# A change to a kernel

A Trainium2 kernel in raw Bass. Each change is traced through the code before it is run; then its result is given, and at the end why.

## The inputs

From the reference program:

~~~python
D_MODEL = 1024
BATCH = 1
SEQ = 512
DEPTH = 2
DEC_BATCH = 8
DEC_SEQ = 1
PAST_LEN = 4096
PAGE_SIZE = 128
N_MIXERS = 2
N_ML = (DEPTH + 1) // 2
N_GD = DEPTH // 2
N_MEM = 256
D_FF = 2816
FFN_RES = 0.5
EPS = 1e-6
ML_HEADS = 4
ML_DV = D_MODEL // ML_HEADS
ML_DQK = ML_DV // 2
ML_CHUNK = 64
ML_PROJ = 2 * ML_HEADS * ML_DQK + 2 * D_MODEL + 2 * ML_HEADS
GD_HEADS = 8
GD_DK = 128
GD_DV = D_MODEL // GD_HEADS
GD_CONV = 4
GD_CHUNK = 64
GD_QKV = 2 * GD_HEADS * GD_DK + GD_HEADS * GD_DV
GD_PROJ = GD_QKV + GD_HEADS * GD_DV + 2 * GD_HEADS
XA_HEADS = 4
XA_DH = D_MODEL // XA_HEADS
kernel_name = 'hybrid_mlstm_gdn_macaron_memory_step'
~~~

The reference program's inputs, by name, type and shape:

~~~text
x_prompt: float32 [1, 512, 1024]
x_sample: float32 [8, 1, 1024]
mem_prompt: float32 [1, 256, 1024]
cache_mem_k: float32 [2, 8, 256, 4, 256]
cache_mem_v: float32 [2, 8, 256, 4, 256]
state_mlstm_C: float32 [1, 8, 4, 128, 256]
state_mlstm_n: float32 [1, 8, 4, 128]
state_mlstm_m: float32 [1, 8, 4]
state_gdn_S: float32 [1, 8, 8, 128, 128]
state_gdn_conv: float32 [1, 8, 3, 3072]
g_ffn1: float32 [2, 1024]
ffn1_w_gate: float32 [2, 1024, 2816]
ffn1_w_up: float32 [2, 1024, 2816]
ffn1_w_down: float32 [2, 2816, 1024]
g_mix: float32 [2, 1024]
ml_w_in: float32 [1, 1024, 3080]
ml_b_i: float32 [1, 4]
ml_b_f: float32 [1, 4]
ml_g_head: float32 [1, 1024]
ml_w_out: float32 [1, 1024, 1024]
gd_w_in: float32 [1, 1024, 4112]
gd_conv_w: float32 [1, 4, 3072]
gd_a_log: float32 [1, 8]
gd_dt_bias: float32 [1, 8]
gd_g_out: float32 [1, 128]
gd_w_out: float32 [1, 1024, 1024]
g_xattn: float32 [2, 1024]
g_mem: float32 [2, 1024]
xa_w_q: float32 [2, 1024, 1024]
xa_w_k: float32 [2, 1024, 1024]
xa_w_v: float32 [2, 1024, 1024]
xa_w_o: float32 [2, 1024, 1024]
g_ffn2: float32 [2, 1024]
ffn2_w_gate: float32 [2, 1024, 2816]
ffn2_w_up: float32 [2, 1024, 2816]
ffn2_w_down: float32 [2, 2816, 1024]
g_final: float32 [1024]
~~~

## The kernel

This version passes the check below. Parts that the changes do not touch are left out, as marked.

~~~python
from contextlib import ExitStack, contextmanager
import concourse.bass as bass
from concourse import mybir
ALU = mybir.AluOpType
ACT = mybir.ActivationFunctionType
AX = mybir.AxisListType
F32 = mybir.dt.float32
F32R = mybir.dt.float32r
BF16 = mybir.dt.bfloat16
P = 128
D = 1024
KC = D // P
# ... lines 13 to 17 left out
FC = FF // P
# ... lines 19 to 49 left out
        self.sem, self.n, self.at = sem, len(names), {x: k + 1 for k, x in enumerate(names)}
# ... lines 51 to 60 left out
def program(nc, a, o):
    with ExitStack() as ctx:
# ... lines 63 to 113 left out
        NP = FC
# ... lines 115 to 136 left out
        M = ctx.enter_context(nc.psum_tensor("M", [P, 4, 512], F32))
# ... lines 138 to 146 left out
        q_split = sem("q_split")
        q_mm = sem("q_mm")
        q_snap = sem("q_snap")
        q_post = sem("q_post")
# ... lines 151 to 163 left out
        ssq_added = sem("ssq_added")
# ... lines 165 to 169 left out
        dve_own = sem("dve_own")
# ... lines 171 to 376 left out
        def pe_unit(pe, ph, j, i, extra=None, apart=True):
# ... lines 378 to 409 left out
        def pe_norm_tok(pe, r):
            pe.wait_ge(ssq_added, (KC - 1) * (r + 1))
# ... lines 412 to 420 left out
        def pe_phase(pe, ph, before={}, mid={}, low={}, second=None):
            r = ph.norm
            for j in range(4):
                def extra(k, j=j):
# ... lines 425 to 432 left out
                    if 2 * k == ph.kn and j == 0 and second:
                        second()
# ... lines 435 to 438 left out
                if ph.kind == "down" and j % 2 == 0:
                    pe.wait_ge(q_post, Q.post(ph.ff, NP - 1, "12" if j == 0 else "21"))
                pe_unit(pe, ph, j, 0, extra, not (j == 0 and (r is not None or 0 in mid and not second) or j < 2 and ph.kind == "down"))
# ... lines 442 to 458 left out
        def sp_phase(sp, ph, first=True, others=True, after={}):
# ... lines 460 to 505 left out
        def act_chunk(act, c, res, gain, ready):
# ... lines 507 to 511 left out
            else:
                if c > 2:
                    act.wait_ge(ssq_added, (KC - 1) * res + c - 2)
                elif res > 0:
                    act.wait_ge(ssq_added, (KC - 1) * res)
# ... lines 517 to 521 left out
        def pool_chunks(pool, res, gu=None):
            for c in range(1, KC):
# ... lines 524 to 526 left out
                if c > 1:
                    pool.wait_ge(ssq_added, (KC - 1) * res + c - 1)
                pool.tensor_tensor(ssq[:], ssq[:], sq[:, c % 2, :], ALU.add).then_inc(ssq_added, 1)
# ... lines 530 to 545 left out
        def act_phase(act, ph, after={}, first_write=None, first={}):
            its = ph.units // 4
            assert not after or its == 2
            def step(i, j, last):
# ... lines 550 to 561 left out
                if ph.kind == "conv":
                    conv_silu(act, 8 * GD_CONV.index(ph) + 4 * i + j - 1)
# ... lines 564 to 590 left out
        def dve_phase(dve, own, ph, after={}, first={}):
# ... lines 592 to 600 left out
            def conv_step(i, j, last):
                u = 4 * i + j
                q = 8 * GD_CONV.index(ph) + u
# ... lines 604 to 751 left out
        def sp_setup(sp):
            for b in range(TB):
                sp.dma_start(xin[:, b, :], a["x_prompt"][0, b * P:(b + 1) * P, :]).then_inc(x_in[b], 16)
        def act_loads(act):
            for dst, src in SETUP:
                act.dma_start(dst, src).then_inc(ins_done, 16)
        def sp_gate(sp, w, c0, n):
            for k, at in ((0, 0), (1, 32)):
                sp.dma_start(gm_raw[:, :, at:at + n],
                             w[:, c0 + k * n:c0 + (k + 1) * n].rearrange("(k p) c -> p k c", p=P)).then_inc(g_in, 16)
        def x_bank(b):
            return (ACC if b < 2 else M)[:, 2 * (b % 2):2 * (b % 2) + 2, :]
        def pe_setup(pe):
            def block(b):
                pe.wait_ge(x_in[b], 16)
                for c in range(KC):
                    mm = pe.transpose(x_bank(b)[:, c // 4, (c % 4) * P:(c % 4 + 1) * P], xin[:, b, c * P:(c + 1) * P], ident[:])
                su_pe.done(mm, "x", b)
            su_pool.wait(pe, "ident")
            for b in range(TB):
                block(b)
            pe.wait_ge(ins_done, 16 * len(SETUP))
            su_dve.wait(pe, "x", 2)
            pe.transpose(M[:, 0, 0:97], vec_in[:], ident[0:97, 0:97])
            pe.transpose(M[:, 0, 128:224], conv_in[:], ident[0:96, 0:96])
            for c in range(KC):
                mm = pe.transpose(M[:, 0, 256 + c * NS:256 + (c + 1) * NS], xin_s[:, c * P:(c + 1) * P], ident[0:NS, 0:NS])
            su_pe.done(mm, "vec")
            su_dve.wait(pe, "x", TB - 1)
            su_act.wait(pe, "x", TB - 1)
        def x_to(b, half):
            return x[:, 4 * half:4 * half + 4, b * P:(b + 1) * P]
        def x_from(b, half):
            return x_bank(b)[:, half, :].rearrange("p (c t) -> p c t", c=4)
        def dve_setup(dve, own):
            def block(b):
                su_pe.wait(dve, "x", b)
                su_dve.done(dve.tensor_copy(x_to(b, 0), x_from(b, 0)), "x", b)
            own.link(dve.memset(tmp[:], 0.0))
            for b in range(TB):
                block(b)
            su_pe.wait(dve, "vec")
            own.link(dve.tensor_copy(cols[:], M[:, 0, 0:97]))
            su_dve.done(dve.tensor_copy(convw[:], M[:, 0, 128:224]), "vec")
            su_dve.done(dve.tensor_copy(x[:, :, LP:T], M[:, 0, 256:256 + KC * NS].rearrange("p (c t) -> p c t", t=NS)), "xs")
            Q.dve_start(dve)
            su_pool.wait(dve, "const")
            dve.tensor_copy(two_r[:], two[:])
            own.link(dve.tensor_copy(ident_r[:], ident[0:40, 0:40]))
        def act_setup(act):
            for b in range(TB):
                su_pe.wait(act, "x", b)
                su_act.done(act.activation(x_to(b, 1), x_from(b, 1), ACT.Copy), "x", b)
            su_dve.wait(act, "xs")
            su_act.wait(act, "x", TB - 1)
            Q.act_start(act)
        def pool_setup(pool, own):
            own.link(pool.memset(masks[:, 2, :], 0.0))
            su_pool.done(pool.affine_select(out=ident[:], in_=masks[:, 2, :], compare_op=ALU.not_equal, fill=1.0, base=0,
                                            pattern=[[-1, P]], channel_multiplier=1), "ident")
            su_pool.done(pool.memset(gm_raw[:], 0.0), "gm")
            own.link(pool.memset(ones[:], 1.0))
            own.link(pool.memset(mhalf[:], -0.5))
            own.link(pool.memset(pick[:], 0.0))
            own.link(pool.memset(pick[:, 39:40], 1.0))
            su_pool.wait(pool, "gm")
            own.link(pool.affine_select(out=causal[:], in_=masks[:, 2, :], compare_op=ALU.is_ge, fill=BIG, base=0,
                                        pattern=[[1, P]], channel_multiplier=-1))
            for l in range(3):
                cur = masks[:, l, :]
                own.link(pool.memset(cur, 1.0))
                if l < 2:
                    B = 32 << l
                    v = cur.rearrange("p (n b) -> p n b", b=B)
                    own.link(pool.affine_select(out=v, in_=v, compare_op=ALU.is_ge, fill=0.0, base=0,
                                                pattern=[[-B, P // B], [0, B]], channel_multiplier=1))
                    own.link(pool.affine_select(out=v, in_=v, compare_op=ALU.is_ge, fill=0.0, base=B - 1,
                                                pattern=[[B, P // B], [0, B]], channel_multiplier=-1))
                if l > 0:
                    own.link(pool.tensor_tensor(level[:, l - 1, :], cur, masks[:, l - 1, :], ALU.subtract))
# ... lines 832 to 837 stand in the diff
                n = phases.index(ph)
# ... lines 839 to 852 stand in the diff
                return 4 * NP * f + 4 * u + "5637".index(name) + 1
            def slot(self, u, name):
                if name == "4":
                    return wq[:, 6] if u % 2 else wq7[:]
                return wq[:, self.SLOT[name]]
            def source(self, u, name):
                if name in self.SUM:
                    return wS[:, self.SUM[name]]
                k, c = {"1": (0, 0), "2": (4, 0), "4": (4, P)}[name]
                return wraw[:, u % 2, k:k + 4, c:c + P]
            def quarter(self, u, name):
                k, c = {"11": (0, 0), "12": (4, 0), "21": (0, P), "22": (4, P)}[name]
                return wraw[:, u % 2, k:k + 4, c:c + P]
            def bank(self, u, name):
                a = (ACC[:, 0], ACC[:, 1], ACC[:, 2]) if u % 2 == 0 else (M[:, 2], ACC[:, 3], M[:, 3])
                return a[{"2": 0, "1": 1, "6": 1, "7": 1, "4": 1, "5": 2, "3": 2}[name]][:, 0:TH]
            def operand(self, name, k):
                if name in "123":
                    c, m = (k if name == "1" else 4 + k), (slice(TH, T) if name == "3" else slice(0, TH))
                    return xg_hi[:, c, m], xg_lo[:, c, m]
                t = "5674".index(name)
                return T_hi[:, t, k], T_lo[:, t, k]
            def raw_wait(self, eng, f, u):
                eng.wait_ge(q_in[u % 2], 16 * (NP // 2 * f + u // 2 + 1))
            def sp(self, sp, ph, m0, m1):
                f, prev = ph.ff, self.before(ph)
                for m in range(m0, m1):
                    if m < 2:
                        if prev is not None:
                            sp.wait_ge(w_split, prev.u0 + prev.units - 2 + m)
                    else:
                        sp.wait_ge(q_split, max(self.split(f, m - 2, name) for name in "142"))
                        sp.wait_ge(q_sum, self.summed(f, m - 2, "7"))
                    sp.dma_start(wraw[:, m % 2], ph.src(m)).then_inc(q_in[m % 2], 16)
            def sp_room(self, sp, f, j):
                if j == 0:
                    sp.wait_ge(q_split, self.split(f, NP - 2, "7"))
                    sp.wait_ge(q_sum, self.summed(f, NP - 2, "7"))
                elif j == 1:
                    sp.wait_ge(q_split, self.split(f, NP - 1, "7"))
                else:
                    sp.wait_ge(q_mm, self.made(f, NP - 1, "5"))
            def product(self, pe, u, name, x=None):
                w, out = self.slot(u, name), self.bank(u, name)
                for k in range(4):
                    if x:
                        x(k)
                    hi, lo = self.operand(name, k)
                    pe.matmul(out, w[:, 0, k], hi, start=k == 0 and name in "152", stop=False, skip_group_check=True)
                    pe.matmul(out, w[:, 0, k], lo, start=False, stop=False, skip_group_check=True)
                    mm = pe.matmul(out, w[:, 1, k], hi, start=False, stop=k == 3, skip_group_check=True)
                mm.then_inc(q_mm, 1)
            def pe_first(self, pe, ph):
                f, r, prev = ph.ff, ph.norm, self.before(ph)
                x = lambda c0: lambda k: pe.wait_ge(xg_ready, KC * r + c0 + k + 1)
                t = lambda n: lambda k: pe.wait_ge(t_ready, 8 * f + n + k + 1)
                if prev is not None:
                    pe.wait_ge(acc_free, prev.t0 + prev.units // prev.per_tile - 1)
                pe.wait_ge(q_split, self.split(f, 0, "1"))
                self.product(pe, 0, "1", x(0))
                if prev is not None:
                    pe.wait_ge(acc_free, prev.t0 + prev.units // prev.per_tile)
                pe.wait_ge(q_split, self.split(f, 0, "5"))
                self.product(pe, 0, "5", t(0))
                pe.wait_ge(q_split, self.split(f, 0, "2"))
                self.product(pe, 0, "2", x(4))
                pe.wait_ge(q_split, self.split(f, 0, "6"))
                pe.wait_ge(q_snap, self.snapped(f, 0, 1))
                self.product(pe, 0, "6", t(4))
                pe_norm_tok(pe, r)
                pe.wait_ge(q_split, self.split(f, 0, "3"))
                pe.wait_ge(q_snap, self.snapped(f, 0, 2))
                self.product(pe, 0, "3")
                pe.wait_ge(q_split, self.split(f, 0, "7"))
                pe.wait_ge(q_snap, self.snapped(f, 0, 3))
                self.product(pe, 0, "7")
                pe_norm_bc(pe, r)
            def pe_pair(self, pe, f, u, i=None):
                n = lambda value, per: value if i is None else i * per + (value - per)
                split = lambda name: pe.wait_ge(q_split, n(self.split(f, u, name), 14))
# ... lines 933 to 939 stand in the diff
                if u >= 2:
                    pe.wait_ge(q_post, n(self.post(f, u - 2, "21"), 8))
# ... lines 942 to 951 stand in the diff
                split("3")
                snapped(2)
                self.product(pe, u, "3")
                split("7")
                snapped(3)
                self.product(pe, u, "7")
                if u == NP - 1:
                    second()
            def pe(self, pe, ph):
                f = ph.ff
                self.pe_first(pe, ph)
                self.pe_pair(pe, f, 1)
                with pe.Fori(1, NP // 2 - 1) as i:
                    for d in range(2):
                        self.pe_pair(pe, f, 2 + d, i)
                for u in (NP - 2, NP - 1):
                    self.pe_pair(pe, f, u)
                pe.wait_ge(q_post, self.post(f, NP - 1, "22"))
                self.product(pe, NP - 1, "4")
            def high(self, act, ph, u, name):
                f, prev = ph.ff, self.before(ph)
                if name in self.SUM:
                    act.wait_ge(q_sum, self.summed(f, u, name))
                else:
                    self.raw_wait(act, f, u)
                if name == "4" and u >= 2:
                    act.wait_ge(q_mm, self.made(f, u - 2, "4"))
                elif name != "4" and u >= 1:
                    act.wait_ge(q_mm, self.made(f, u - 1, name))
                elif prev is not None and name in "15":
                    act.wait_ge(w_split, prev.u0 + prev.units)
                    act.wait_ge(mm_done, prev.u0 + prev.units - 1)
                elif prev is not None:
                    act.wait_ge(mm_done, prev.u0 + prev.units)
                elif name == "4":
                    su_pe.wait(act, "x", TB - 1)
                act.activation(self.slot(u, name)[:, 0], self.source(u, name), ACT.Copy).then_inc(q_high, 1)
            def low(self, dve, ph, u, name):
                dve.wait_ge(q_high, self.split(ph.ff, u, name))
                w = self.slot(u, name)
                dve.tensor_tensor(w[:, 1], self.source(u, name), w[:, 0].bitcast(F32), ALU.subtract).then_inc(q_split, 1)
            def act_x(self, act, ph, c):
                m = slice(0, TH if c < 4 else T)
                act.activation(xg_hi[:, c, m], x[:, c, m], ACT.Copy, scale=gcol(ph.gain, c)).then_inc(xg_hi_done, 1)
            def act_b12(self, act, ph, c):
                act.activation(B12f[:, c], x[:, c, TH:T], ACT.Copy, scale=gcol(ph.gain, c)).then_inc(t_b12, 1)
            def act_t(self, act, f, n):
                act.wait_ge(t_f, 8 * f + n + 1)
                if n < 4:
                    act.activation(T_hi[:, 0, n], T1f[:, n], ACT.Copy).then_inc(t_hi, 1)
                else:
                    act.activation(T_hi[:, 1:4, n - 4], T3f[:, n % 2], ACT.Copy).then_inc(t_hi, 1)
            def act_square(self, act, c, res):
                if c == 0:
                    act.activation(ssq[:], x[:, c, :], ACT.Square).then_inc(sq_done, 1)
                else:
                    if c > 2:
                        act.wait_ge(ssq_added, (KC - 1) * res + c - 2)
                    elif res > 0:
                        act.wait_ge(ssq_added, (KC - 1) * res)
                    act.activation(sq[:, c % 2, :], x[:, c, :], ACT.Square).then_inc(sq_done, 1)
            def dve_x(self, dve, ph, c):
                m = slice(0, TH if c < 4 else T)
                dve.wait_ge(xg_hi_done, KC * ph.res + c + 1)
                dve.scalar_tensor_tensor(xg_lo[:, c, m], x[:, c, m], gcol(ph.gain, c), xg_hi[:, c, m].bitcast(F32),
                                         ALU.mult, ALU.subtract).then_inc(xg_ready, 1)
            def dve_t1(self, dve, ph, f, c):
                dve.wait_ge(t_b12, 4 * f + c + 1)
                dve.scalar_tensor_tensor(T1f[:, c], x[:, c, 0:TH], gcol(ph.gain, c), B12f[:, c],
                                         ALU.mult, ALU.subtract).then_inc(t_f, 1)
            def dve_t23(self, dve, ph, f, c):
                if c > 1:
                    dve.wait_ge(t_hi, 8 * f + 3 + c)
                    dve.wait_ge(t_ready, 8 * f + 3 + c)
                g = gcol(ph.gain, 4 + c)
                dve.scalar_tensor_tensor(T3f[:, c % 2, 0], x[:, 4 + c, TH:T], g, T1f[:, c], ALU.mult, ALU.add).then_inc(t_two, 1)
                dve.scalar_tensor_tensor(T3f[:, c % 2, 1], x[:, 4 + c, TH:T], g, B12f[:, c], ALU.mult, ALU.subtract)
            def dve_t4(self, dve, ph, f, c):
                dve.wait_ge(t_two, 4 * f + c + 1)
                dve.scalar_tensor_tensor(T3f[:, c % 2, 2], x[:, 4 + c, 0:TH], gcol(ph.gain, 4 + c), T3f[:, c % 2, 0],
# ... lines 1032 to 1161 left out
            def silu(self, act, f, u, t):
                if t == 0:
                    act.wait_ge(q_gate, NP // 2 * f + u // 2 + 1)
                else:
                    act.wait_ge(q_post, self.post(f, u, "21"))
                act.activation(sq[:, t], sq[:, t], ACT.Silu).then_inc(silu_done, 1)
            def hid_high(self, act, f, n):
                if n % 2 == 0:
                    act.wait_ge(q_hid, NP // 2 * f + n // 2 + 1)
                else:
                    act.wait_ge(q_post, self.post(f, n, "21"))
                if n < 3:
                    act.wait_ge(q_split, self.split(f, NP - 1, "7"))
                elif n != 11:
                    u, name = ((NP - 1, "5") if n < 7 else (NP - 1, "4") if n < 11 else (NP - 2, "4") if n < 14
                               else (NP - 1, "6") if n < 18 else (NP - 1, "7"))
# ... lines 1178 to 1182 left out
            def down_high(self, act, ph, j):
                dn = ph.next
                act.wait_ge(w_in[j], 16 * (dn.u0 // 4 + 1))
                act.wait_ge(q_mm, self.made(ph.ff, NP - 1, "62"[j]))
                act.activation(w_hi[:, j, 0:FH * P], raw[:, j, 0:FH * P], ACT.Copy).then_inc(w_hi_done, 1)
            def down_low(self, dve, ph, j):
                dn = ph.next
                dve.wait_ge(w_hi_done, dn.u0 + j + 1)
                dve.wait_ge(q_mm, self.made(ph.ff, NP - 1, "74"[j]))
                dve.tensor_tensor(w_lo[:, j, 0:FH * P], raw[:, j, 0:FH * P], w_hi[:, j, 0:FH * P].bitcast(F32),
                                  ALU.subtract).then_inc(w_split, 1)
            def act(self, act, ph):
                f = ph.ff
                for u in range(NP - 1):
                    if u > 0:
                        self.high(act, ph, u, "7")
                    self.keep_part(act, f, u, 1)
                    self.high(act, ph, u + 1, "1")
                    self.keep_part(act, f, u, 2)
                    self.high(act, ph, u + 1, "5")
                    if u % 2:
                        self.silu(act, f, u - 1, 0)
                    self.high(act, ph, u + 1, "4")
                    self.high(act, ph, u + 1, "2")
                    if u % 2:
                        self.silu(act, f, u - 1, 1)
                    self.keep_part(act, f, u, 3)
                    self.high(act, ph, u + 1, "6")
                    self.high(act, ph, u + 1, "3")
                u = NP - 1
                self.high(act, ph, u, "7")
                self.keep_part(act, f, u, 1)
                self.hid_high(act, f, 0)
                self.hid_high(act, f, 1)
                self.keep_part(act, f, u, 2)
                self.silu(act, f, u - 1, 0)
                self.hid_high(act, f, 2)
                self.keep_part(act, f, u, 3)
                self.silu(act, f, u - 1, 1)
                self.down_high(act, ph, 0)
                for n in range(3, 7):
                    self.hid_high(act, f, n)
                self.down_high(act, ph, 1)
                for n in range(7, FC):
                    self.hid_high(act, f, n)
            def c11(self, dve, f, u):
                dve.wait_ge(q_mm, self.made(f, u, "2"))
                dve.wait_ge(q_snap, self.snapped(f, u, 1))
                dve.tensor_tensor(self.to(u, 0)[:, 0:TH], self.bank(u, "2"), snap[:, u % 2, 0], ALU.add).then_inc(q_post, 1)
            def c12(self, dve, f, u):
                dve.wait_ge(q_mm, self.made(f, u, "3"))
                dve.wait_ge(q_snap, self.snapped(f, u, 3))
                dve.tensor_tensor(self.to(u, 0)[:, TH:T], snap[:, u % 2, 2], self.bank(u, "3"), ALU.subtract).then_inc(q_post, 1)
            def c22(self, dve, f, u):
                dve.wait_ge(q_mm, self.made(f, u, "7"))
                dve.wait_ge(q_snap, self.snapped(f, u, 2))
                dve.tensor_tensor(self.to(u, 1)[:, TH:T], self.bank(u, "7"), snap[:, u % 2, 1], ALU.subtract).then_inc(q_post, 1)
            def c21(self, dve, f, u):
                dve.wait_ge(q_mm, self.made(f, u, "4"))
                dve.tensor_tensor(self.to(u, 1)[:, 0:TH], self.bank(u, "4"), self.scale(u, 1)[:, 0:TH], ALU.mult).then_inc(q_post, 1)
            def to(self, u, t):
                return hid[:, u - 1 + t] if u % 2 else sq[:, t]
            def scale(self, u, t):
                return sq[:, t] if u % 2 else R[:]
            def scaled_wait(self, dve, f, u, t):
                if u % 2:
                    dve.wait_ge(q_sr, 2 * (NP // 2 * f + u // 2) + t + 1)
            def half2(self, dve, f, u):
                self.scaled_wait(dve, f, u, 1)
                dve.wait_ge(q_post, self.post(f, u, "22"))
                y = self.to(u, 1)[:, TH:T]
                dve.tensor_tensor(y, y, self.scale(u, 1)[:, TH:T], ALU.mult)
            def full1(self, dve, f, u):
                self.scaled_wait(dve, f, u, 0)
                dve.wait_ge(q_post, self.post(f, u, "11" if u == NP - 1 else "12"))
                y = self.to(u, 0)
                dve.tensor_tensor(y, y, self.scale(u, 0), ALU.mult).then_inc(q_hid if u % 2 else q_gate, 1)
            def dve(self, dve, own, ph):
                f, r = ph.ff, ph.norm
                for u in range(NP - 1):
                    if u > 0:
                        self.c22(dve, f, u - 1)
                        self.low(dve, ph, u, "7")
                        if u % 2:
# ... lines 1267 to 1280 stand in the diff
                    self.low(dve, ph, u + 1, "6")
                    self.c12(dve, f, u)
                    self.low(dve, ph, u + 1, "3")
                    if u == 0:
                        dve_spread(dve, own, r)
                    self.full1(dve, f, u)
                u = NP - 1
                self.c22(dve, f, u - 1)
                self.low(dve, ph, u, "7")
                self.half2(dve, f, u - 1)
                self.hid_low(dve, f, 0)
                self.hid_low(dve, f, 1)
                self.c21(dve, f, u - 1)
                self.hid_low(dve, f, 2)
                self.c12(dve, f, u)
                self.c22(dve, f, u)
                self.down_low(dve, ph, 0)
                self.c11(dve, f, u)
                for n in range(3, 5):
                    self.hid_low(dve, f, n)
                self.half2(dve, f, u)
                self.c21(dve, f, u)
                for n in range(5, 7):
                    self.hid_low(dve, f, n)
                self.full1(dve, f, u)
                for n in range(7, 10):
                    self.hid_low(dve, f, n)
                self.down_low(dve, ph, 1)
                for n in range(10, FC):
                    self.hid_low(dve, f, n)
            def total(self, pool, f, u, name):
                if name == "5":
                    self.raw_wait(pool, f, u)
                if u > 0:
                    pool.wait_ge(q_split, self.split(f, u - 1, name))
                if name in "63":
                    pool.wait_ge(q_sum, self.summed(f, u, "5" if name == "6" else "6"))
                q = lambda n: self.quarter(u, n)
                a, b, op = {"5": (q("21"), q("22"), ALU.add), "6": (wS[:, 0], q("11"), ALU.subtract),
                            "3": (wS[:, 1], q("12"), ALU.subtract), "7": (q("11"), q("21"), ALU.subtract)}[name]
                pool.tensor_tensor(wS[:, self.SUM[name]], a, b, op).then_inc(q_sum, 1)
            def pool_first(self, pool, ph):
                prev = self.before(ph)
                if prev is None:
                    su_pe.wait(pool, "x", TB - 1)
                else:
                    pool.wait_ge(mm_done, prev.u0 + prev.units - 1)
                for name in "563":
                    self.total(pool, ph.ff, 0, name)
            def pool_second(self, pool, ph):
                prev = self.before(ph)
                if prev is not None and prev.kind == "down":
                    pool.wait_ge(mm_done, prev.u0 + prev.units)
                self.total(pool, ph.ff, 0, "7")
                self.total(pool, ph.ff, 1, "5")
            def ranged(self, pool, f, u, t):
                pool.wait_ge(silu_done, 2 * (NP // 2 * f + u // 2) + t + 1)
                pool.tensor_tensor(sq[:, t], sq[:, t], R[:], ALU.mult).then_inc(q_sr, 1)
            def pool(self, pool, ph):
                f = ph.ff
                for u in range(NP):
                    if u < NP - 1:
                        for name in "637":
                            self.total(pool, f, u + 1, name)
                    if u % 2:
                        self.ranged(pool, f, u - 1, 0)
                    if u < NP - 2:
                        self.total(pool, f, u + 2, "5")
                    if u % 2:
                        self.ranged(pool, f, u - 1, 1)
        Q = Quads()
        rm = keep[:, 392:394]
        macc = keep[:, 390:392]
        sc = keep[:, 0:64]
        P32 = keep[0:32, 64:320]
        def pool_cache(pool, l, phs):
            for n in range(2 * NS):
                if n < RING:
                    pool.wait_ge(mm_done, phs[1].u0)
                elif n < NS + RING:
# ... lines 1361 to 1403 left out
            def low():
                at_act.wait(dve, "memhi", r=l)
                for c in range(KC):
                    ins = dve.scalar_tensor_tensor(memg_lo[:, c, :], memT[:, c, :], gcol(f"g_mem:{l}", c),
                                                   memg_hi[:, c, :].bitcast(F32), ALU.mult, ALU.subtract)
                at_dve.done(ins, "memlo")
# ... lines 1410 to 1645 left out
            def low(h):
                at_act.wait(dve, "pT", h, r=l)
                at_dve.done(dve.tensor_tensor(prT_lo[:], ACC[:, 0:2, :], prT_hi[:].bitcast(F32), ALU.subtract), "pl", h)
# ... lines 1649 to 2188 left out
                def low(h):
                    ml_act.wait(pool, "yh", h)
                    c = slice(2 * h, 2 * h + 2)
                    ml_pool.done(pool.tensor_tensor(ml_y_lo[:, c, 0:LP], pm[:, 16 + 2 * h:18 + 2 * h, 0:LP],
                                                    ml_y_hi[:, c, 0:LP].bitcast(F32), ALU.subtract), "yl", h)
# ... lines 2194 to 2278 left out
        class Gdn:
# ... lines 2280 to 2599 left out
            def outer(self, pe, h):
                n = UPDATES.index(h)
# ... lines 2602 to 2889 left out
            def update(self, dve, h):
# ... lines 2891 to 2893 left out
                n = UPDATES.index(h)
# ... lines 2895 to 3056 left out
                def low(c):
                    gd_act.wait(pool, "yh", c)
                    t = slice(c * P, (c + 1) * P)
                    gd_pool.done(pool.tensor_tensor(gy_lo[:, :, t], gp[:, 24:32, t], gy_hi[:, :, t].bitcast(F32), ALU.subtract),
                                 "y", c)
# ... lines 3062 to 3084 left out
        def pe_final(pe):
# ... lines 3086 to 3096 left out
            pe.wait_ge(ssq_added, (KC - 1) * (NRES + 1))
# ... lines 3098 to 3125 left out
        def pool_final(pool, res):
            for c in range(1, KC):
                pool.wait_ge(sq_done, KC * res + c + 1)
                if c > 1:
                    pool.wait_ge(ssq_added, (KC - 1) * res + c - 1)
                pool.tensor_tensor(ssq[:], ssq[:], sq[:, c % 2, :], ALU.add).then_inc(ssq_added, 1)
# ... lines 3132 to 3176 left out
        def _(sp):
# ... lines 3178 to 3180 left out
            Q.sp(sp, FF10[0], 2, NP)
# ... lines 3182 to 3188 left out
            for ph in FF20 + FF11:
                if ph.kind == "gateup":
                    Q.sp(sp, ph, 0, NP)
# ... lines 3192 to 3203 left out
            Q.sp(sp, FF21[0], 0, NP)
# ... lines 3205 to 3209 left out
        def _(pe):
# ... lines 3211 to 3236 left out
            pe_phase(pe, GD_OUT, mid=mid, low=low, second=lambda: GDX.second_half(pe))
# ... lines 3238 to 3373 left out
~~~

## The check

Each version is built for the chip and then run in the instruction-level simulator with its race detector on. The run must end, and the outputs must be finite and agree with the reference within bounds. A version can fail by a data race, a semaphore race, a deadlock, NaN or inf, wrong values, a read of memory that it has not written, or a refusal by the build. The simulator fills memory that was never written with NaN and refuses most reads of bytes that still belong to an earlier tile.

## Change 1, to the kernel above

~~~diff
--- before.py
+++ after.py
@@ -832,6 +832,7 @@
             su_pool.done(pool.tensor_tensor(two[:], ident[0:40, 0:NS], ident[0:40, 32:40], ALU.add), "const")
         class Quads:
             ORDER, FIRST, LAST = "1542637", "1526374", "1546372"
+            PE_ORDER = "1524637"
             SLOT = {"1": 1, "5": 0, "6": 2, "3": 4, "7": 5, "2": 3}
             SUM = {"5": 0, "6": 1, "3": 2, "7": 3}
             def before(self, ph):
@@ -839,14 +840,18 @@
                 return phases[n - 1] if n > 0 else None
             def made(self, f, u, name):
                 if name == "4":
-                    return 7 * NP * f + (7 * u + 9 if u < NP - 1 else 7 * NP)
+                    return 7 * NP * f + (7 * u + 10 if u < NP - 2 else 7 * u + 9 if u < NP - 1 else 7 * NP)
                 if u == 0:
                     return 7 * NP * f + "152637".index(name) + 1
-                return 7 * NP * f + 7 * u + (self.LAST if u == NP - 1 else self.ORDER).index(name)
+                return 7 * NP * f + 7 * u + (self.LAST if u == NP - 1 else self.PE_ORDER).index(name)
             def split(self, f, u, name):
                 return 7 * NP * f + 7 * u + (self.FIRST if u == 0 else self.ORDER).index(name) + 1
             def post(self, f, u, name):
-                return 4 * NP * f + 4 * u + (["12", "22", "11", "21"] if u == NP - 1 else ["11", "12", "22", "21"]).index(name) + 1
+                if u == NP - 1:
+                    at = {"12": 1, "22": 2, "11": 3, "21": 4}
+                else:
+                    at = {"11": 0 if u > 0 else 1, "12": 2, "22": 3, "21": 5 if u < NP - 2 else 4}
+                return 4 * NP * f + 4 * u + at[name]
             def snapped(self, f, u, n):
                 return 3 * NP * f + 3 * u + n
             def summed(self, f, u, name):
@@ -933,7 +938,7 @@
                 snapped = lambda k: pe.wait_ge(q_snap, n(self.snapped(f, u, k), 6))
                 def second():
                     if u == 1:
-                        pe.wait_ge(q_post, self.post(f, 0, "12"))
+                        pe.wait_ge(q_post, self.post(f, 0, "22"))
                     split("2")
                     self.product(pe, u, "2")
                 split("1")
@@ -942,10 +947,10 @@
                 self.product(pe, u, "1")
                 split("5")
                 self.product(pe, u, "5")
+                if u < NP - 1:
+                    second()
                 pe.wait_ge(q_post, n(self.post(f, u - 1, "22"), 8))
                 self.product(pe, u - 1, "4")
-                if u < NP - 1:
-                    second()
                 split("6")
                 snapped(1)
                 self.product(pe, u, "6")
@@ -1267,14 +1272,14 @@
                             self.half2(dve, f, u - 1)
                     self.low(dve, ph, u + 1, "1")
                     self.low(dve, ph, u + 1, "5")
+                    if u == 0:
+                        dve.wait_ge(ssq_added, (KC - 1) * (r + 1))
+                    self.low(dve, ph, u + 1, "4")
+                    self.c11(dve, f, u)
                     if u > 0:
                         if u % 2 == 0:
                             self.half2(dve, f, u - 1)
                         self.c21(dve, f, u - 1)
-                    else:
-                        dve.wait_ge(ssq_added, (KC - 1) * (r + 1))
-                    self.low(dve, ph, u + 1, "4")
-                    self.c11(dve, f, u)
                     self.low(dve, ph, u + 1, "2")
                     if u == 0:
                         dve_mean(dve, r)
~~~

### Trace

1. The hunks, in order.
- Hunk 1 adds the string `PE_ORDER = "1524637"`.
- Hunk 2 changes `made` (q_mm targets): "4" is `7u+10` below NP-2, and other names index PE_ORDER. It changes `post` (q_post targets): "11" at +0 for 0<u<NP-1, and "21" at +5 for u<NP-2.
- Hunk 3 makes `second()` for u=1 wait for post(0,"22") instead of "12".
- Hunk 4 moves PE product "2" of u ahead of product "4" of u-1. The banks are ACC0/M2 and ACC1/ACC3.
- Hunk 5 (DVE) puts `low(u+1,"4")` and `c11(u)` before `half2(u-1)` and `c21(u-1)`. Buffers include sq, hid, snap and wq.

2. Does q_mm agree with the PE order? `pe_first` issues 1,5,2,6,3,7, giving 1..6, which `"152637".index(name)+1` matches. Pair 1 issues 1,5,2,4(0),6,3,7 as 7..13. made(1,"1")=7, made(1,"2")=9, made(0,"4")=10, made(1,"6")=11, made(1,"7")=13. A middle pair u gives 7u..7u+6, with 4(u-1) at 7u+3 = 7(u-1)+10. Pair NP-1 issues 1,5,4,6,3,7,2, which is LAST. There 4(NP-2) is 7(NP-1)+2 = 7(NP-2)+9, the middle branch. The final "4" is 7NP. Every target is exact.

3. Does q_post agree with the DVE order?
- u=0: c11(0)=1, c12(0)=2.
- u=1: c22(0)=3, c11(1)=4, c21(0)=5, c12(1)=6.
- u=2: c22(1)=7, c11(2)=8, c21(1)=9, c12(2)=10.

The table gives post(0,·)=1,2,3,5, and for u=1: "11"=4, "12"=6, "22"=7, "21"=9. At u=NP-2: c22(NP-3)=4(NP-3)+3, c11(NP-2)=4(NP-3)+4, c21(NP-3)=+5, c12(NP-2)=4(NP-2)+2. The tail issues c22(NP-2)=+3 and c21(NP-2)=+4, and "21" takes 4 because NP-2 is not below NP-2. Then c12,c22,c11,c21 of NP-1 are 1..4. All match.

4. The PE Fori computes `i*8 + (value-8)`. At i=1, u=2 waits post(0,"21")=5, and at i=2 it is 13 = post(2,"21"). The last trip is i=NP/2-2, u=NP-4 and NP-3, whose u-2 stays below NP-2, so the +5 form holds there. Pairs NP-2 and NP-1 are static and read post(NP-4) and post(NP-3), also +5. `split` uses period 14 and its order string was not altered; the DVE lows are still 1,5,4,2,6,3,7.

5. Does the earlier product "2" of pair 1 overwrite M2 while the norm still uses it? Formerly it stood after the PE wait on post(0,"22"), since 4(0) came first. Now `second()` itself waits for post(0,"22")=3. c22(0) is issued in DVE trip 1, after `dve_mean`, `c12(0)` and `dve_spread` of trip 0. VectorE is strict FIFO, as the Trainium skill's PSUM page says. Its VectorE page warns that queue order alone does not make data visible, but here PE only overwrites what earlier reads consumed. The protection equals the former one, so any norm use of M2 keeps it. The norm bodies are left out.

6. Bank reuse for "2" at u≥2: product 2(u) writes the bank that c11(u-2) read. Pair u waits for post(u-2,"21") before product "1", and that count now lies past post(u-2,"11") and post(u-2,"12"). The bank shared by 1,6,7,4 is last read by c21(u-2), the very instruction waited for. Product 4(u-1) follows the wait for post(u-1,"22"), which also comes after snap reads. 2(u) and 4(u-1) lie in opposite parities: for u=2, ACC0 against ACC3. While c11(u) reads bank 2(u), PE can already write 6(u), which is not in that bank. No bank × quadrant conflict appears.

7. Operands of 2(u): `split("2")` precedes it, and `xg` chunks 4..7 were waited for in `pe_first`. Product 4(u-1) has no split wait of its own. split(u-1,"4") is below split(u,"1"), which pair u has already met. Slot "4" is refilled by `high(u+1,"4")` only after made(u-1,"4")=7u+3, and slot "2" only after made(u,"2").

8. Does moving c11(u) spoil SBUF data? For even u, c11 writes sq[:,0,0:TH], while half2(u-1) and c21(u-1) read sq[:,1] and write hid. The last use of sq[:,0], `full1(u-1)`, itself waited for q_sr, so the silu and ranged writes are past; its own read is covered by the count of c22(u-1), which comes back to DVE ahead of c11(u) through product 4(u-1), `high(u+1,"4")` and `low(u+1,"4")`. For odd u, c11 writes hid[:,u-1] and c21(u-1) writes sq[:,1,0:TH]. These are disjoint. snap[:,u%2,0] is read by c11(u) after snapped(u,1). Its next product, 1(u+2), starts only after post(u,"21"); the body of `keep_part` is left out, but its input follows that product.

9. half2 has no increment, so does c21 still publish it? For odd u half2(u-1) stands after low 7 and before c21(u-1). For even u it is directly in front of c21(u-1). Its `scaled_wait(...,1)` also still precedes c21's read of sq[:,1]. `silu(...,1)` and `hid_high` wait for post "21", behind half2 as before. At u=0 the ssq_added wait still precedes `low "4"` and c11(0), which overwrites sq[:,0].

10. Is there a cycle? DVE trip u: c22(u-1) needs 7(u-1). low(u+1,"4") needs ACT's high, which needs PE 4(u-1). That needs 1,5,2 of u and post(u-1,"22"). 2(u) needs low(u,"2"), issued in trip u-1 behind c21(u-2), which needs 4(u-2) from pair u-1. So each dependency goes to earlier work. c11(u) needs 2(u), ahead of 4(u-1) in PE order. c21(u-1) then needs 4(u-1).
ACT at odd u waits in silu(u-1,1) for c21(u-1), with high(u+1,"4") already issued; low(u+1,"2") sits behind c21 and holds nothing back there. Pool's ranged(u-1,1) follows that silu, and half2(u) in trip u+1 waits for it. Pool's total(u+2,"5") before it needs split(u+1,"5"), from trip u, and raw data whose SP wait is on splits and sums of u. Pair 1: post(0,"22") needs 7(0), completed by `pe_first`, and trip 0 of DVE asks nothing from pair 1. No loop closes.

11. The tail: pair NP-1 keeps "2" last, c11(NP-1) waits for 7NP-1, and `down_high` and `down_low` use made with LAST, or 7NP for "4". hid_high's (NP-2,"4") remains 7u+9. The next phase's waits on post(NP-1,"12"/"21") keep their values. No new operand type or memory is used.

12. Forecast: both count tables reproduce the new queues at first, middle and last trips, and no hazard was found. The riskiest access is product "2" of u=1 into M2 beside the norm's use, closed by `pe.wait_ge(q_post, self.post(f, 0, "22"))`. What remains is risk in hidden bodies (keep_part, the norm helpers). A pass is expected.

Verdict before the run: it passes the check (chance of passing: 90 in 100).

### Result

The version passed the check. It also gave the right result on a Trainium2 chip.

## Why change 1 passed

A near version failed with a data race:

~~~text
PsumBankConflict: PSUM bank conflict (core 0): DVE READ(M) and the earlier PE WRITE(M) both use PSUM bank 6, partitions 0-31, and nothing orders them: the earlier instruction is PE instruction #149 and engine DVE is only synchronized with PE instructions through #124.
Prior Instruction I-1379 :  PE Matmult wait:S[q_split]>=11 out=[dt.float32@M_set+1024:[[2048, 128], [1, 260]]] in=[dt.float32r@xg_hi_set+2080:[[4160, 128], [1, 260]], dt.float32r@wq_60_set+3072:[[7168, 128], [1, 128]]] start_tensor_calc=True stop_tensor_calc=False tile_size=(128, 128) tile_position=(0, 0) 
[cut]
~~~

From that version to this one:

~~~diff
--- before.py
+++ after.py
@@ -939,5 +939,5 @@
                 def second():
                     if u == 1:
-                        pe.wait_ge(q_post, self.post(f, 0, "12"))
+                        pe.wait_ge(q_post, self.post(f, 0, "22"))
                     split("2")
                     self.product(pe, u, "2")
~~~

The weakest place is the first "2" product of `u == 1`. The change lifts it above `pe.wait_ge(q_post, n(self.post(f, u - 1, "22"), 8))`, which used to shield it. Its target is `M[:, 2]`. The line that keeps it right is `pe.wait_ge(q_post, self.post(f, 0, "22"))`, count 3.

The near version waited there for `"12"`, count 2. That count is posted by `self.c12(dve, f, u)` of trip `u == 0`, which stands before `dve_spread(dve, own, r)` in the DVE queue. Count 3 is posted by `c22(0)` in the next trip, behind `dve_spread`.

The message fits. The PE write waits `S[q_split]>=11`, and `split(0, 1, "2")` is 7+3+1 = 11. Its output `M_set+1024` is column 2 of `M`, since 1024 is 2 × 512. The DVE side is only named `READ(M)` in bank 6. It is likely a read in `dve_spread`, whose body is left out.

The deciding rule comes from the message (two engines in one PSUM bank and partitions need an order). The PSUM page of the Trainium skill gives the same rule per bank × quadrant and calls ScalarE and VectorE queues strict FIFO.

The trace in hindsight. The forecast was right. Step 5 decided it: it asked whether product "2" of pair 1 overwrites M2 during the norm, and placed `c22(0)` after `dve_mean`, `c12(0)` and `dve_spread`. Recounted: `made(0,"4")` = 10, `post(0,"21")` = 5, `post(2,"21")` = 13, `made(NP-1,"2")` = 7NP-1. Step 5 rested on the left-out norm bodies and step 8 on the left-out `keep_part`. The simulator pass finds no race there, and the near failure shows that the bank 6 use in step 5 is real; the chip run gave the right result.

To carry over. When a matmul is moved above a semaphore wait, find every other user of its PSUM bank that the old wait covered, one-time work of the first trip included. Check that the count now waited for is posted by the last such read, by a compute instruction or a drain behind it in that engine's queue, or by an instruction that itself comes after a wait for such a count.
